# A change to a kernel

A Trainium2 kernel in raw Bass. Each change is traced through the code before it is run; then its result is given, and at the end why.

## The inputs

From the reference program:

~~~python
D_MODEL = 1024
BATCH = 1
SEQ = 512
DEPTH = 1
D_G = D_MODEL // 4
N_GROUPS = 5
D_MIX = N_GROUPS * D_G
N_SUB = 4
HEAD_DIM = D_G // N_SUB
CONV_A = 3
CONV_D = 31
CHUNK = 128
POOL_WINDOWS = (2, 4, 8, 16)
MEM_LEN = 256
LN_EPS = 1e-5
DEEPNORM_ALPHA = (2.0 * DEPTH) ** 0.25
DEEPNORM_BETA = (8.0 * DEPTH) ** -0.25
SPLIT_SIZES = (D_G, D_G, D_G, D_G, D_G, D_G, D_G, D_G, D_G, D_MIX)
D_IN = sum(SPLIT_SIZES)
SPLIT_OFFSETS = tuple(int(o) for o in np.cumsum(SPLIT_SIZES)[:-1])
DEPTH_2 = 2
N_MIXERS = 2
N_MLSTM = (DEPTH_2 + 1) // 2
N_HGRN = DEPTH_2 // 2
CHUNK_2 = 64
M_HEADS = 8
M_DV = D_MODEL // M_HEADS
M_DQK = M_DV // 2
M_QK = M_HEADS * M_DQK
M_V = M_HEADS * M_DV
M_PROJ = 2 * M_QK + 2 * M_V + 2 * M_HEADS
CONV_K = 4
IGATE_CAP = 15.0
HG_EXPAND = 128
HG_HEADS = D_MODEL // HG_EXPAND
HG_DK = HG_EXPAND
HG_DV = D_MODEL // HG_HEADS
HG_PROJ = 2 * HG_HEADS * HG_DK + 2 * D_MODEL
D_FF = 2816
N_EXPERTS = 8
TOP_K = 2
D_FF_EXPERT = D_FF // 2
EPS = 1e-6
NEG = -1e30
def setup_inputs(seed=0):
    out = dict(first_inputs(seed))
    for name, value in second_inputs(seed + 1).items():
        if name != "x":
            out[name + "_2"] = value
    return out
def setup_inputs(seed=0):
    import zlib
    import numpy as np
    out = dict(_drawn_inputs(seed))
    spreads = {}
    factors = {'mem': 3.363,
     'sg_ln_g': 8.0,
     'sg_ln_b': 8.0,
     'sg_b': 4.582,
     'pool_scale': 3.612,
     'cc_dw_b': 8.0,
     'cc_ln_g': 6.406,
     'cc_ln_b': 6.761,
     'w_kv': 3.581,
     'norm1_w_2': 5.624,
     'norm2_w_2': 3.582,
     'final_norm_w_2': 8.894,
     'm_i_bias_2': 8.0,
     'm_conv_b_2': 55.938,
     'm_norm_w_2': 8.0,
     'h_norm_w_2': 8.0}
    for name, (base, spread) in spreads.items():
        noise = np.random.default_rng([zlib.crc32(name.encode()), seed]).standard_normal(out[name].shape)
        drawn = base * np.exp(spread * noise) if base else spread * noise
        out[name] = __import__('jax').numpy.asarray(drawn.astype(out[name].dtype))
    for name, factor in factors.items():
        out[name] = (out[name] * factor).astype(out[name].dtype)
    return out
~~~

## The kernel

This version passes the check below. Parts that the changes do not touch are left out, as marked.

~~~python
import itertools
from contextlib import ExitStack
import concourse.bass as bass
from concourse import mybir
F32 = mybir.dt.float32
U32 = mybir.dt.uint32
ALU = mybir.AluOpType
ACT = mybir.ActivationFunctionType
AX = mybir.AxisListType.X
P = 128
S = 512
ST = S // P
D = 1024
KD = D // P
DG = 256
# ... lines 16 to 19 left out
FFE = FF // 2
KF = FF // P
KE = FFE // P
EXPERTS = 8
ALPHA = 2.0 ** 0.25
SLOTS = 8
SLOT = 11 * P
BANKS = 4
BIG = 1e30
COND = 1024
CHUNKS = 4
CAP = 192
CAPS = (CAP, 192, 160, 160, 144, 128, 128, 128)
FIRST = tuple(sum(CAPS[:r]) for r in range(EXPERTS))
GATHERS = -(-sum(CAPS) // P)
ROWS = GATHERS * P
# ... lines 36 to 54 left out
        self.sem, self.n = sem, 0
    def on(self, eng):
        def step(ins):
            self.n += 1
            ins.then_inc(self.sem, 1)
            eng.wait_ge(self.sem, self.n)
            return ins
        return step
class Stream:
    def __init__(self):
        self.uses, self.last, self.done = [0] * SLOTS, [0] * SLOTS, 0
# ... lines 66 to 68 left out
        plan.n, plan.kt, plan.dram, plan.base = n, kt, dram, base
        plan.done = self.done
# ... lines 71 to 83 left out
def rows(i, n):
    return slice(i * n, (i + 1) * n)
# ... lines 86 to 89 left out
        self.X = sb("x_res", [P, KD, S])
        self.HN = sb("x_norm", [P, KD, S])
        self.A = sb("act", [P, 32, S])
        self.W = sb("work", [P, 18, S])
        self.ring = sb("ring", [P, SLOTS, SLOT])
# ... lines 95 to 98 left out
        self.ones1024 = sb("ones1024", [P, P])
        self.ones = sb("ones", [P, P])
        self.lvl = sb("lvl", [P, 8, P], U32)
        self.more = sb("more", [P, 2, S])
# ... lines 103 to 127 left out
        self.ps = ctx.enter_context(nc.psum_tensor("banks", [P, 8, S], F32))
        self.loaded = [self.sem(f"slot{s}_loaded") for s in range(SLOTS)]
        self.blocks_done = self.sem("blocks_done")
        self.evac = self.sem("blocks_out")
        self.vlink, self.alink, self.glink = (Link(self.sem(n)) for n in ("dve_step", "act_step", "pool_step"))
# ... lines 133 to 140 left out
        self.stored = self.sem("stored")
        self.products, self.partials, self.combined, self.inputs, self.added = (self.sem("pair_" + n) for n in (
            "products", "partials", "weights_combined", "inputs_combined", "parts_added"))
# ... lines 144 to 151 left out
    def c(self, name):
        a, b = CCOL[name]
        return self.cst[:, a:b]
def load_first(m, sp, plan, last=SLOTS, first=0):
# ... lines 156 to 180 left out
    def one(b, s, use, block=block):
# ... lines 182 to 224 left out
        last = m.nc.tensor.matmul(out, lhs(k), rhs(k), start=(k == 0 and not onto), stop=(k == n - 1),
                                  skip_group_check=onto)
# ... lines 227 to 234 left out
def combine_inputs(m, eng, engine, act, sums, base, only=None):
# ... lines 236 to 238 left out
    if only in (None, S3):
        made(a11, a21, s3, ALU.subtract, S3)
    if only in (None, S1):
        made(a21, a22, s1, ALU.add, S1)
    if only in (None, S2):
        made(s1, a11, s2, ALU.subtract, S2)
    if only in (None, S4):
        made(a12, s2, s4, ALU.subtract, S4)
class Pairs:
    def __init__(self, m, plan, first, n, act, sums, banks, by_pool, tokens=(), sets=None):
        self.m, self.plan, self.first, self.n, self.act, self.sums, self.banks = m, plan, first, n, act, sums, banks
# ... lines 250 to 257 left out
        part = lambda q, i: m.ring[:, 4 * q + 2 * i:4 * q + 2 * i + 2, D + 2 * P:D + 3 * P]
# ... lines 259 to 389 left out
    def add(self, eng, j, which, to):
        m = self.m
        r1, r2, r3 = self.banks(j)
        a, b = to
        engine = m.nc.gpsimd if self.by_pool else m.nc.vector
        made = lambda out, x, y: give(eng, engine.tensor_tensor(self.halves(out), x, y, ALU.add), m.added,
                                      self.added_no(j, which))
        if which == C11:
            if self.by_pool:
                eng.wait_ge(m.partials, self.partial_no(j, self.OF_2))
                made(a[:, LO], self.halves(a[:, LO]), self.of_1)
            else:
                eng.wait_ge(m.products, self.product_no(j, P2))
                eng.wait_ge(m.partials, self.partial_no(j, self.OF_1))
                made(a[:, LO], self.halves(r3), self.of_1)
        elif which == C22:
            eng.wait_ge(m.partials, self.partial_no(j, self.OF_165))
            made(b[:, HI], self.halves(b[:, HI]), self.of_7)
        else:
            if self.by_pool:
                eng.wait_ge(m.partials, self.partial_no(j, self.OF_74))
                made(a[:, HI], self.halves(a[:, HI]), self.of_16)
            else:
                eng.wait_ge(m.products, self.product_no(j, P4))
                made(a[:, HI], self.halves(r2), self.of_16)
class Norm:
    def __init__(self, m, v, ones, sq, std, eps, centred, waits=True, bank=4):
# ... lines 417 to 420 left out
        self.v, self.ones, self.sq, self.std, self.eps, self.bank = v, ones, sq, std, eps, bank
# ... lines 422 to 429 left out
        bank, nt = m.ps[:, self.bank, :], self.n
# ... lines 431 to 436 left out
        bank = m.ps[:, self.bank + 1, :]
# ... lines 438 to 443 left out
    def square(self, m, act):
        if self.mean_k:
            act.wait_ge(m.norm_cent, self.mean_k)
        elif self.in_k:
            act.wait_ge(m.norm_in, self.in_k)
        m.nc.scalar.activation(self.sq, self.v, ACT.Square).then_inc(m.norm_sq, 1)
    def root(self, m, act, load=True):
        if load:
            m.nc.scalar.preload_act_table_set("natural_log_exp_and_others")
        act.wait_ge(m.norm_var, self.k)
        m.alink.on(act)(m.nc.scalar.activation(self.std, m.ps[:, self.bank + 1, :], ACT.Ln, bias=self.eps))
        m.nc.scalar.activation(self.std, self.std, ACT.Exp, scale=-0.5).then_inc(m.norm_std, 1)
# ... lines 456 to 463 left out
    def invert(self, m, dve):
        dve.wait_ge(m.norm_std, self.k)
    def spread(self, n=None):
        return self.std.unsqueeze(1).broadcast_to([P, n or self.n, S])
class TokenNorm:
    def __init__(self, m, layer, half, spread=True, sums=True):
        m.rms += sums
        m.rms_spreads += spread
        self.i, self.base, self.sums = m.rms, (m.rms - 1) * KD, (m.rms - 1) * (KD - 1)
        self.spread_n, self.scaled = m.rms_spreads, (m.rms_spreads - 1) * KD
        self.scale, self.shift = scale_of(m, layer, half), shift_of(m, layer, half)
        self.sq = m.W[:, 8:10, :]
        self.acc = m.W[:, 10, :]
        self.std, self.inv = m.small[:, 40:40 + ST], m.small[:, 44:44 + ST]
        self.bank = 6
    def square(self, m, act, k, x, bias=0.0):
        if k >= 2:
            act.wait_ge(m.rms_sum, self.sums + k - 1)
        m.nc.scalar.activation(self.acc if k == 0 else self.sq[:, k % 2, :], x, ACT.Square,
                               bias=bias).then_inc(m.rms_sq, 1)
    def add(self, m, pool, k):
        pool.wait_ge(m.rms_sq, self.base + k + 1)
        if k:
            pool.wait_ge(m.rms_sum, self.sums + k)
            m.nc.gpsimd.tensor_tensor(self.acc, self.acc, self.sq[:, k % 2, :], ALU.add).then_inc(m.rms_sum, 1)
        else:
            pool.sem_inc(m.rms_sum, 1)
    def stat(self, m, pe, parts):
        for n, (part, sem, count) in enumerate(parts):
            pe.wait_ge(sem, count)
            for t in range(ST):
                last = m.nc.tensor.matmul(m.ps[:, self.bank, t:t + 1], part[:, rows(t, P)], m.ones1024[:, 0:1],
                                          start=(n == 0 and t == 0), stop=(n == len(parts) - 1 and t == ST - 1))
        last.then_inc(m.rms_stat, 1)
# ... lines 498 to 500 left out
    def root(self, m, act):
        act.wait_ge(m.rms_stat, self.i)
        m.nc.scalar.activation(self.std, m.ps[:, self.bank, 0:ST], ACT.Sqrt, bias=m.c("eps6")).then_inc(m.rms_std, 1)
    def invert(self, m, dve):
        dve.wait_ge(m.rms_std, self.i)
        m.nc.vector.reciprocal(self.inv, self.std).then_inc(m.rms_inv, 1)
    def spread(self, m, pe):
        pe.wait_ge(m.rms_inv, self.i)
        for t in range(ST):
            last = m.nc.tensor.matmul(m.ps[:, 7, rows(t, P)], self.inv[:, t:t + 1].broadcast_to([P, P]), m.c("ident"),
                                      start=True, stop=True)
        last.then_inc(m.rms_spread, 1)
    def scale_tiles(self, m, dve):
        dve.wait_ge(m.rms_spread, self.spread_n)
        for k in range(KD):
            m.nc.vector.scalar_tensor_tensor(m.HN[:, k, :], m.X[:, k, :], self.scale(k), m.ps[:, 7, :], ALU.mult,
                                             ALU.mult).then_inc(m.rms_half, 1)
# ... lines 518 to 524 left out
def give(eng, ins, sem, count, by=1):
    ins.then_inc(sem, by)
    eng.wait_ge(sem, count)
DA, DGT, XC, XA, BA, CA, V, U, Q, GATE = 0, 2, 4, 6, 8, 10, 12, 14, 16, 18
YA, YB, YC, YD, YE = 0, 2, 4, 6, 8
# ... lines 530 to 534 left out
GROUPS, FIRST_GROUPS, EARLY_GROUPS, FIRST_CHUNKS, FFN_CHUNKS = 12 * D // COND, 3, 5, 4, 3
# ... lines 536 to 545 left out
        to = layer * 48 + half * 24 + 8
# ... lines 547 to 550 left out
        last = m.nc.tensor.matmul(m.ps[:, bank, c * 8 + j:c * 8 + j + 1], sums[:, rows(j, P)], m.ones[:, 0:1],
                                  start=True, stop=True)
    return last
def stage_first(m, a):
    nc, A, W, ps = m.nc, m.A, m.W, m.ps
# ... lines 556 to 560 left out
    sums = m.first_sums = wide(m.spare[:])
# ... lines 562 to 582 left out
    stat = lambda h, i: m.small[:, 16 * (h % 2) + 4 * i:16 * (h % 2) + 4 * i + 4]
# ... lines 584 to 741 left out
            def spread(c):
                pe.wait_ge(m.acc_ready, c + 1)
                spread_group(m, sums, 6, 0).then_inc(m.acc_done, 1)
# ... lines 745 to 926 left out
            def scale(j):
                for i in range(2):
                    h = 2 * j + i
                    dve.wait_ge(probs, h + 1)
                    step(nc.vector.reciprocal(ri(h), rs(h)))
                    give(dve, nc.vector.tensor_tensor(prob[i], prob[i],
                                                      ri(h).unsqueeze(2).broadcast_to([P, ST, MEM]), ALU.mult),
                         probs_scaled, h + 1)
# ... lines 935 to 1030 left out
    nc, X, W, A, ps = m.nc, m.X, m.W, m.A, m.ps
# ... lines 1032 to 1034 left out
    sums = [wide(A[:, 2 * i:2 * i + 2, :]) for i in range(CHUNKS, CHUNKS + EARLY_GROUPS - FIRST_GROUPS)]
# ... lines 1036 to 1038 left out
    sq, gsq = A[:, 12:14, :], A[:, 14:16, :]
    sq_sum, gsq_sum, xg_sum, xgb_sum, x_sum, total = (A[:, 16 + i, :] for i in range(6))
# ... lines 1041 to 1043 left out
    part, mean_g2, mean_gb, mean_b2 = cols[:, 32:35], cols[:, 36:37], cols[:, 37:38], cols[:, 38:39]
# ... lines 1045 to 1049 left out
    square, var, root, inv, shifted, first, cross, power = (small(i) for i in range(8))
    order = [2, 0, 3, 1, 4, 5, 6, 7]
    chunk_in, loaded_before = m.chunk_in, FIRST_GROUPS * KD // FIRST_CHUNKS
    summed, centred, squared, added, stat, spread_in, rooted, inverse, m.ln_rows, m.ln_biased = (
        m.sem("ln_" + n) for n in ("summed", "centred", "squared", "squares_added", "stat", "variance", "std", "inverse",
                                   "rows", "biased"))
# ... lines 1056 to 1135 left out
            def spread(bank, values):
                for t in range(ST):
                    last = nc.tensor.matmul(ps[:, bank, rows(t, P)], values[:, t:t + 1].broadcast_to([P, P]),
                                            m.c("ident"), start=True, stop=True)
                return last
# ... lines 1141 to 1274 left out
        last = m.nc.tensor.matmul(m.ps[:, b % BANKS, :], m.ring[:, s, rows(k, P)], act_in[:, k, :], start=(k == 0),
                                  stop=(k == kt - 1))
# ... lines 1277 to 1283 left out
def stage_m(m):
    nc, A, W, ps = m.nc, m.A, m.W, m.ps
# ... lines 1286 to 1308 left out
    with nc.Block() as block:
# ... lines 1310 to 1397 left out
        def _(act):
# ... lines 1399 to 1411 left out
            for k in range(KD):
# ... lines 1413 to 1417 left out
                nc.scalar.activation(m.HN[:, k, :], m.HN[:, k, :], ACT.Identity,
                                     bias=norm_in.shift(k)).then_inc(m.hn_ready, 1)
# ... lines 1420 to 1457 left out
        def _(pool):
# ... lines 1459 to 1467 left out
            def add_keys(h):
# ... lines 1469 to 1471 left out
                total, p = key_sum[:, h % 2, :], probs[h % 2]
# ... lines 1473 to 1576 left out
def stage_ffn(m):
    nc, A, W, X, HN, ps = m.nc, m.A, m.W, m.X, m.HN, m.ps
    up, down = m.plans["ffn_up"], m.plans["ffn_down"]
# ... lines 1580 to 1591 left out
    sums = [flat(A[:, 28 + 2 * i:30 + 2 * i, :]) for i in range(2)]
# ... lines 1593 to 1597 left out
    norm_out.sq, norm_out.acc = m.spare[:], work[:, 3 * a_dn:3 * a_dn + S]
    late, per = GROUPS - EARLY_GROUPS, 3
    pairs, outs = KF, KD // 2
    last = pairs - 1
# ... lines 1602 to 1611 left out
    bank = lambda j, i: ps[:, 3 * (j % 2) + i, 0:HALF]
    with nc.Block() as block:
# ... lines 1614 to 1769 left out
        def _(dve):
# ... lines 1771 to 1828 left out
            def add(d, half, value, done=0):
                x = X[:, d, half]
                made = nc.vector.scalar_tensor_tensor(x, value, gate(d), x, ALU.mult, ALU.add)
                if done:
                    give(dve, made, m.evac, down.done + done, 2)
                else:
                    step(made)
            for i in range(outs):
# ... lines 1837 to 1848 left out
                dve.wait_ge(m.blocks_done, down.done + 4 * i + 4)
# ... lines 1850 to 1862 left out
CROSS = [(0, 1), (2, 3), (1, 2), (1, 3), (0, 2), (0, 3)]
# ... lines 1864 to 1874 left out
def stage_h(m):
    nc, A, W, ps = m.nc, m.A, m.W, m.ps
# ... lines 1877 to 1881 left out
    lb_in, lb_exp, log_in, log_out, b_ready = (m.sem("h_" + n) for n in (
        "lb_in", "lb_exp", "log_in", "logs", "sums"))
    t_ready, e_ready, q_ready, k_ready, level_done, level_out, edge_in, cross_in, cross_done, cross_out, \
        head_done, head_out, scored, score_out, score_turned = (m.sem("hh_" + n) for n in (
# ... lines 1886 to 1893 left out
    late = lambda t, j: t.rearrange("p (n c) -> p n c", c=2 ** j)[:, :, 2 ** (j - 1):]
# ... lines 1895 to 1916 left out
    with nc.Block() as block:
# ... lines 1918 to 1923 left out
        def _(pe):
            by_feature = by_features(m, m.HN, KD)
            def project(kind, h):
# ... lines 1927 to 1932 left out
                make(ps[:, b % 2, :], m.ring[:, s, :]).then_inc(m.blocks_done, 1)
            def values(h):
# ... lines 1935 to 1939 left out
                for t in range(ST):
                    parts = [(t, atts[h % 2][:, t, :])] + [(s, cross[:, i, :]) for i, (s, tt) in enumerate(CROSS)
# ... lines 1942 to 1955 left out
            for h in range(HEADS):
                for j in range(LEVELS):
# ... lines 1958 to 1976 left out
                    width = P // 2 if j else P
# ... lines 1978 to 1999 left out
            for b in range(4, out.n):
                pe.wait_ge(m.evac, out.done + b - BANKS + 1)
# ... lines 2002 to 2019 left out
        def _(act):
            step = m.alink.on(act)
            def take(kind, h):
                act.wait_ge(m.blocks_done, out_of(kind, h))
# ... lines 2024 to 2029 left out
            def take_pair(j):
                (kind_a, h_a), (kind_b, h_b) = H_PAIRS[j]
                a, b = tiles(j)
                act.wait_ge(m.blocks_done, pairs.blocks_no(j))
                act.wait_ge(m.added, pairs.added_no(j, C21))
                if kind_b == "v":
                    nc.scalar.activation(b[:, LO], pairs.banks(j)[0], ACT.Copy).then_inc(m.evac, 2)
# ... lines 2037 to 2068 left out
            def edges(h):
                b = b_of(h)
                step(nc.scalar.activation(eq[:, P:], b[:, P:], ACT.Exp))
                for t in range(ST - 1):
                    last = nc.scalar.activation(ek[:, rows(t, P)], b[:, rows(t, P)], ACT.Exp, scale=-1.0,
                                                bias=b[:, (t + 1) * P - 1:(t + 1) * P])
# ... lines 2075 to 2184 left out
        def _(dve):
# ... lines 2186 to 2193 left out
            def sums(h):
# ... lines 2195 to 2226 left out
            def add(h, j):
                which = {P2: C11, P5: C22, P4: C21}
                for n, i in beside(h, j):
                    if i + 1 in which:
                        pairs.add(dve, n, which[i + 1], tiles(n))
# ... lines 2232 to 2285 left out
def stage_moe(m, a):
    nc, A, W, ps = m.nc, m.A, m.W, m.ps
    norm, final = m.norm_after["h_out"], m.norm_after["moe"]
    gate2 = gate_of(m, 1, 1)
# ... lines 2290 to 2293 left out
    logits, l2, eq, one1, one2, both, place = (tok(i) for i in range(7))
# ... lines 2295 to 2306 left out
    exp_in, exp_out, chosen, placed, first_slots, ids, tables, scattered, row_ready, row_out, row_stored, x0_made, \
        x0_out = (m.sem("r_" + n) for n in (
            "exp_in", "exp", "chosen", "ranks", "first_slots", "ids", "tables", "scattered", "row_turned", "row_out",
            "row_stored", "first_inputs", "first_inputs_out"))
    up, down = 2 * KE, KD
    total = up + down
    done = m.stream.done
    used = [len(range(s, total, SLOTS)) for s in range(SLOTS)]
    uses = list(m.stream.uses)
    per_pass = EXPERTS * total
# ... lines 2317 to 2320 left out
    order = m.sem("e_order")
# ... lines 2322 to 2327 left out
    hid = flat[:, KD * ROWS:KD * ROWS + KE * CAP].rearrange("p (k c) -> p k c", c=CAP)
    yT = flat[:, KD * ROWS + KE * CAP:KD * ROWS + (KE + KD) * CAP].rearrange("p (k c) -> p k c", c=CAP)
    rows_of = lambda r: out_rows[r % 2][0].rearrange("p a c -> p (a c)")
    silu_t = [W[:, 16 + i, 0:CAP] for i in range(2)]
    out_rows = [(m.HN[:, 4 * i:4 * i + 2, :], m.HN[:, 4 * i + 2:4 * i + 4, :]) for i in range(2)]
# ... lines 2333 to 2340 stand in the diff
    final.bank = again.bank = 4
# ... lines 2342 to 2347 stand in the diff
    early_at = over_at + 1 + EXPERTS
    late_at = early_at + 2 * ST
    added_early = lambda d: max(1, 2 * d)
    added_last = lambda d: min(2 * d + 3, 2 * KD)
    idx_in, turned, turned_out, silu, y_turned, y_copied = (
        m.sem("e_" + n) for n in ("rows_in", "turned", "turned_out", "silu", "y_turned", "y_copied"))
    y_stored = [m.sem(f"e_y_stored{i}") for i in range(2)]
    stored = [sum(16 * parts[q] for q in range(i, EXPERTS, 2)) for i in range(2)]
    unstored = [16 * (i == last_rank % 2) for i in range(2)]
    slots_in, slots_turned, slots_out, early_turned, last_mixed, added, mixed = (m.sem("e_" + n) for n in (
        "last_slots", "last_slots_turned", "last_slots_out", "early_turned", "last_mixed", "added", "early_mixed"))
    got_sem = [m.sem(f"e_gathered{i}") for i in range(BUFS)]
    def passes(eng, body, finish=None, between=(), late=None):
        body(0)
        if finish:
            finish()
        eng.wait_ge(tables, 1)
        n = eng.value_load(too_many, min_val=0, max_val=S)
        with eng.If(n > 0):
            for sem, count in between:
                eng.wait_ge(sem, count)
            if between:
                eng.sem_inc(order, 1)
            with eng.Fori(1, PASSES) as p:
                body(p)
            if late:
                late()
# ... lines 2375 to 2380 left out
    with nc.Block() as block:
        @block.gpsimd
        def _(pool):
# ... lines 2384 to 2392 left out
            def body(p):
                if not first_pass(p):
                    for i in range(2):
                        pool.wait_ge(y_stored[i], stored_by(i, p))
# ... lines 2397 to 2411 left out
                pool.wait_ge(tables, 2)
                for i in range(2):
# ... lines 2414 to 2420 stand in the diff
                    for j in range(2):
                        c = at + j * ST + t
# ... lines 2423 to 2425 left out
            def late():
                pool.wait_ge(turned, PASSES * GATHERS - 1)
                for i in range(2):
# ... lines 2429 to 2435 stand in the diff
            def body(p):
                with sp.Fori(0, EXPERTS) as r:
                    e = sp.value_load(m.table[0:1, bass.ds(r + (over_at + 1), 1)], min_val=0, max_val=EXPERTS - 1)
                    for b in range(total):
                        s = b % SLOTS
                        prev = b - SLOTS if b >= SLOTS else (used[s] - 1) * SLOTS + s - total
                        sp.wait_ge(m.blocks_done, p * per_pass + r * total + (done + prev + 1))
                        src = a["w_moe_up"][e * up + b] if b < up else a["w_moe_down"][e * down + (b - up)]
                        w = D if b < up else FFE
                        sp.dma_start(m.ring[:, s, 0:w], src).then_inc(m.loaded[s], 16)
            def store(norm):
                for k in range(KD):
                    sp.wait_ge(m.rms_half, norm.scaled + k + 1)
                    sp.dma_start(a["out"][:, k, :], m.HN[:, k, :]).then_inc(m.stored, 16)
            def late():
                store(again)
                sp.wait_ge(m.stored, 2 * 16 * KD)
            passes(sp, body, lambda: store(final), [(m.stored, 16 * KD)], late)
            sp.wait_ge(m.stored, 16 * KD)
        @block.tensor
        def _(pe):
# ... lines 2457 to 2466 left out
            nc.tensor.matmul(ps[:, 5, 0:(ST + 1) * EXPERTS], m.c("before"), both_of(ST + 1), start=True, stop=False)
# ... lines 2468 to 2482 left out
            def body(p):
# ... lines 2484 to 2492 left out
                def turn_result(r):
                    pe.wait_ge(m.evac, p * per_pass + (r * total + done + total))
# ... lines 2495 to 2503 stand in the diff
                    pe.wait_ge(y_copied, p * copies)
                    pe.sem_inc(order, 1)
                    for i in range(need[0]):
                        turn(i)
                for r in range(EXPERTS):
                    base, cap = r * total + done, CAPS[r]
# ... lines 2510 to 2514 left out
                    closing = first_pass(p) and r == last_rank
                    if closing:
                        turn_slots()
                    for b in range(total):
                        s = b % SLOTS
                        if b == 4 and 0 < r <= turned_ranks:
                            turn_result(r - 1)
                        if closing and b >= up:
# ... lines 2523 to 2529 stand in the diff
                            pe.wait_ge(m.evac, p * per_pass + (base + up))
                            pe.sem_inc(order, 1)
                        pe.wait_ge(m.loaded[s], p * (16 * used[s] * EXPERTS) + 16 * (uses[s] + r * used[s] + b // SLOTS + 1))
# ... lines 2533 to 2538 stand in the diff
                            w, act = m.ring[:, s, rows(k, P)], (xT[:, k, FIRST[r]:FIRST[r] + cap] if b < up else
                                                                hid[:, k, 0:cap])
                            if b >= up and r >= turned_ranks:
                                w, act = act, w
                            last = nc.tensor.matmul(ps[:, b % BANKS, 0:cap], w, act, start=(k == 0),
# ... lines 2544 to 2551 stand in the diff
                    last = nc.tensor.transpose(ps[:, 6, rows(t, P)], last_slots[:, rows(t, P)], m.c("ident"))
                last.then_inc(slots_turned, 1)
            def turn_early(d):
                if d >= 2:
                    pe.wait_ge(added, added_early(d - 2))
# ... lines 2557 to 2560 left out
            def mix_last(d):
                pe.wait_ge(slots_out, 1)
                if d >= 2:
                    pe.wait_ge(added, added_last(d - 2))
# ... lines 2565 to 2570 stand in the diff
                pe.wait_ge(turned_out, PASSES * GATHERS - 1)
                pe.wait_ge(mixed, 2 * ST)
                for k in range(KD):
# ... lines 2574 to 2586 stand in the diff
            for t in range(ST):
                act.wait_ge(row_ready, t + 1)
                give(act, nc.scalar.activation(x_rows[:, t, :].rearrange("p (a c) -> p a c", c=S),
                                               ps[:, 2 * (t % 2):2 * (t % 2) + 2, :], ACT.Copy,
                                               scale=norm.inv[:, t:t + 1]), row_out, t + 1)
                act.dma_start(m.d_rows[rows(t, P), :], x_rows[:, t, :]).then_inc(row_stored, 16)
            for k in range(KD):
                act.wait_ge(x0_made, k + 1)
                nc.scalar.activation(xT[:, k, 0:CAP], ps[:, x0_banks[k % len(x0_banks)], 0:CAP], ACT.Identity,
                                     bias=norm.shift(k), scale=norm.scale(k)).then_inc(x0_out, 1)
            act.wait_ge(exp_in, 1)
            give(act, nc.scalar.activation(w2, w2, ACT.Exp), exp_out, 1)
            def body(p):
                def take_turned(i):
                    act.wait_ge(turned, p * GATHERS + i)
                    pair = 4 + 2 * (i % 2)
                    for k in range(KD):
                        last = nc.scalar.activation(xT[:, k, rows(i, P)], ps[:, pair + k // 4, rows(k % 4, P)],
# ... lines 2605 to 2620 stand in the diff
                def result_rows(at, n):
                    return m.d_first[at:at + n, :] if first_pass(p) else m.d_result[bass.ds((p - 1) * ROWS + at, n), :]
                def store(r, main):
                    act.dma_start(result_rows(FIRST[r], P),
                                  main.rearrange("p a c -> p (a c)")).then_inc(y_stored[r % 2], 16)
# ... lines 2626 to 2628 left out
                for r in range(EXPERTS):
                    base, cap = r * total + done, CAPS[r]
                    closing = first_pass(p) and r == last_rank
                    for j in range(KE):
                        if j == 2 and 0 < r <= turned_ranks:
                            take_result(r - 1)
                        if j == 2 and closing:
                            act.wait_ge(slots_turned, 1)
                            nc.scalar.activation(slots_last, ps[:, 6, :], ACT.Copy).then_inc(slots_out, 1)
                        act.wait_ge(m.blocks_done, p * per_pass + (base + 2 * j + 1))
                        act.wait_ge(m.evac, p * per_pass + (base + max(2 * (j - 1), 0)))
                        nc.scalar.activation(silu_t[j % 2][:, 0:cap], ps[:, 2 * j % BANKS, 0:cap],
                                             ACT.Silu).then_inc(silu, 1)
# ... lines 2642 to 2663 stand in the diff
                    if r >= turned_ranks:
                        act.wait_ge(m.evac, p * per_pass + (base + total))
                        store(r, out_rows[r % 2][0])
                for i in range(2):
                    act.wait_ge(y_stored[i], p * stored[i] + (stored[i] - unstored[i]))
                act.sem_inc(order, 1)
# ... lines 2670 to 2682 stand in the diff
            def best(l, top, one):
                step(nc.vector.tensor_reduce(top, l, AX, ALU.max))
# ... lines 2685 to 2753 left out
            for t in range(ST):
                to = last_slots[:, rows(t, P)]
                step(nc.vector.tensor_scalar(to, m.slot_no[:, 0:P], moved[:, t:t + 1], w1[:, t:t + 1], ALU.is_equal,
# ... lines 2757 to 2759 left out
                last = nc.vector.tensor_tensor(to, to, other_slots, ALU.add)
# ... lines 2761 to 2770 left out
            def add(k, bank, count):
                give(dve, nc.vector.scalar_tensor_tensor(m.X[:, k, :], ps[:, bank, :], gate2(k), m.X[:, k, :],
                                                         ALU.mult, ALU.add), added, count)
            def add_early(d):
                dve.wait_ge(early_turned, d + 1)
                add(d, 4 + d % 2, added_early(d))
# ... lines 2777 to 2794 stand in the diff
                for r in range(EXPERTS):
                    base, cap = r * total + done, CAPS[r]
                    closing = first_pass(p) and r == last_rank
                    for j in range(KE):
                        dve.wait_ge(silu, p * (KE * EXPERTS) + (r * KE + j + 1))
                        dve.wait_ge(m.blocks_done, p * per_pass + (base + 2 * j + 2))
                        nc.vector.tensor_tensor(hid[:, j, 0:cap], silu_t[j % 2][:, 0:cap],
                                                ps[:, (2 * j + 1) % BANKS, 0:cap], ALU.mult).then_inc(m.evac, 2)
                        if closing and 4 <= j < 4 + ST:
                            mix(j - 4, 1)
                    if closing:
                        add_early(0)
# ... lines 2807 to 2816 stand in the diff
        m = Chip(nc, ctx)
        m.stream, m.cond_w = Stream(), a["cond_w"]
# ... lines 2819 to 2821 left out
        m.norm_after = {name: TokenNorm(m, *which) for name, which in (
            ("out", (0, 0, True, False)), ("m_out", (0, 1)), ("ffn_down", (1, 0)), ("h_out", (1, 1, False)),
            ("moe", (1, 1)), ("late", (1, 1)))}
# ... lines 2825 to 2835 left out
def lay_out(np, i):
# ... lines 2837 to 2867 left out
    m_in, up = i["m_w_in_2"][0], 2 * HEADS
# ... lines 2869 to 2880 left out
    down = i["ffn_w_down_2"][0].reshape(2, KE, P, KD, P).transpose(3, 0, 2, 1, 4)
# ... lines 2882 to 2898 left out
~~~

## The check

Each version is built for the chip and then run in the instruction-level simulator with its race detector on. The run must end, and the outputs must be finite and agree with the reference within bounds. A version can fail by a data race, a semaphore race, a deadlock, NaN or inf, wrong values, a read of memory that it has not written, or a refusal by the build. The simulator fills memory that was never written with NaN and refuses most reads of bytes that still belong to an earlier tile.

## Change 1, to the kernel above

~~~diff
--- before.py
+++ after.py
@@ -2333,8 +2333,18 @@
     need = [-(-(FIRST[r] + CAPS[r]) // P) for r in range(EXPERTS)]
     last_rank, blank = EXPERTS - 1, sum(CAPS)
     turned_ranks = sum(cap > P for cap in CAPS)
-    copies = 2 * turned_ranks
-    parts = [2 if cap > P else 1 for cap in CAPS]
+    tail_groups, tails = [], m.more[:].rearrange("p a c -> p (a c)").rearrange("p (k c) -> p k c", c=P)
+    for r in range(turned_ranks):
+        if not tail_groups or sum(CAPS[q] - P for q in tail_groups[-1] + [r]) > P:
+            tail_groups.append([])
+        tail_groups[-1].append(r)
+    group_of = {r: group for group in tail_groups for r in group}
+    tail_at = {r: sum(CAPS[q] - P for q in group if q < r) for r, group in group_of.items()}
+    closes_group = lambda r: group_of[r][-1] == r
+    copies_until = lambda r: r + 1 + sum(group[-1] <= r for group in tail_groups)
+    copies = copies_until(turned_ranks - 1)
+    parts = [1 + (len(group_of[r]) if r < turned_ranks and closes_group(r) else 0) for r in range(EXPERTS)]
+    pair_bank = lambda b: (up + (b - up) // 2) % BANKS
     after = KD * ROWS + KE * CAP
     again = m.norm_after["late"]
     final.scale = again.scale = lambda k: m.p("final", k)
@@ -2342,6 +2352,7 @@
     final.sq = again.sq = flat[:, after:after + 2 * S].rearrange("p (a c) -> p a c", c=S)
     final.acc = again.acc = flat[:, after + 2 * S:after + 3 * S]
     after += KD * CAP
+    inverse, mix_banks, stat_banks = final.sq[:, 0, :], (7, 5), (4, 6)
     last_slots, slots_last = flat[:, after:after + S], flat[:, after + S:after + 2 * S]
     other_slots = flat[:, after + 2 * S:after + 2 * S + P]
     of_choice, moved, in_range = m.small[:, 3 * ST:5 * ST], m.small[:, 48:48 + 2 * ST], m.small[:, 28:28 + 2 * ST]
@@ -2414,7 +2425,7 @@
                     pool.wait_ge(y_stored[i], stored[i] - unstored[i])
                 pool.sem_inc(order, 1)
                 gather(m.d_first, early_at)
-                for k in range(KD - 2):
+                for k in range(KD - 1):
                     final.add(m, pool, k)
             def gather(table, at):
                 for t in range(ST):
@@ -2429,7 +2440,7 @@
                     pool.wait_ge(y_stored[i], PASSES * stored[i] - unstored[i])
                 pool.sem_inc(order, 1)
                 gather(m.d_result, late_at)
-            passes(pool, body, between=[(added, 2 * KD)], late=late)
+            passes(pool, body, between=[(added, 2 * KD + 1)], late=late)
         @block.sync
         def _(sp):
             sp.wait_ge(ids, 1)
@@ -2495,9 +2506,9 @@
                     pe.wait_ge(turned_out, p * GATHERS + (need[min(r + 1, EXPERTS - 1)] - 1))
                     for k in range(KD):
                         last = nc.tensor.transpose(ps[:, 4 + k // 4, rows(k % 4, P)], yT[:, k, 0:P], m.c("ident"))
-                    tail = CAPS[r] - P
-                    for k in range(KD if tail else 0):
-                        last = nc.tensor.transpose(ps[0:tail, 6 + k // 4, rows(k % 4, P)], yT[:, k, P:CAPS[r]],
+                    width = tail_at[r] + CAPS[r] - P
+                    for k in range(KD if closes_group(r) else 0):
+                        last = nc.tensor.transpose(ps[0:width, 6 + k // 4, rows(k % 4, P)], tails[:, k, 0:width],
                                                    m.c("ident"))
                     last.then_inc(y_turned, 1)
                 if not first_pass(p):
@@ -2523,7 +2534,7 @@
                             turn_early(b - up)
                         if b == up:
                             if 0 < r <= turned_ranks:
-                                pe.wait_ge(y_copied, p * copies + 2 * r)
+                                pe.wait_ge(y_copied, p * copies + copies_until(r - 1))
                                 pe.sem_inc(order, 1)
                             for i in tiles_beside(p, r):
                                 turn(i)
@@ -2533,6 +2544,10 @@
                         prev = b - BANKS if b >= BANKS else max(range(b, total, BANKS)) - total
                         pe.wait_ge(m.evac, p * per_pass + (base + prev + 1))
                         kt = KD if b < up else KE
+                        if b >= up and r >= turned_ranks and not closing:
+                            if (b - up) % 2:
+                                rows_pair(p, r, b - 1)
+                            continue
                         for k in range(kt):
                             if closing and b > up and k == kt // 2:
                                 mix_last(b - up - 1)
@@ -2544,8 +2559,16 @@
                                                     stop=(k == kt - 1))
                         last.then_inc(m.blocks_done, 1)
                     if closing:
-                        mix_last(KD - 1)
+                        mix_half(0)
+                        mix_half(1)
                         return
+            def rows_pair(p, r, b):
+                s = b % SLOTS
+                for k in range(KE):
+                    last = nc.tensor.matmul(ps[:, pair_bank(b), 0:2 * P].rearrange("p (a c) -> p a c", c=P),
+                                            hid[:, k, 0:P], m.ring[:, s:s + 2, rows(k, P)], start=(k == 0),
+                                            stop=(k == KE - 1))
+                last.then_inc(m.blocks_done, 2)
             def turn_slots():
                 pe.wait_ge(slots_in, 1)
                 for t in range(ST):
@@ -2565,6 +2588,13 @@
                 pe.wait_ge(m.evac, last_rank * total + done + up + d + 1)
                 nc.tensor.matmul(ps[:, 6 + d % 2, :], rows_of(last_rank)[:, rows(d, P)], slots_last, start=True,
                                  stop=True).then_inc(last_mixed, 1)
+            def mix_half(i):
+                d = KD - 1
+                pe.wait_ge(added, added_early(d) if i else added_last(d - 2))
+                if i == 0:
+                    pe.wait_ge(m.evac, last_rank * total + done + total)
+                nc.tensor.matmul(ps[:, mix_banks[i], rows(i, DG)], rows_of(last_rank)[:, rows(d, P)],
+                                 slots_last[:, rows(i, DG)], start=True, stop=True).then_inc(last_mixed, 1)
             def late():
                 pe.wait_ge(m.evac, PASSES * per_pass + done)
                 pe.wait_ge(y_copied, PASSES * copies)
@@ -2574,13 +2604,18 @@
                     for t in range(ST):
                         last = nc.tensor.transpose(ps[:, k, rows(t, P)], got[2 * t][:, rows(k, P)], m.c("ident"))
                 last.then_inc(early_turned, 1)
-                again.stat(m, pe, [(part, added, 3 * KD + 1) for part in (again.acc, again.sq[:, 0, :], again.sq[:, 1, :])])
+                again.stat(m, pe, [(part, added, 3 * KD + 2) for part in (again.acc, again.sq[:, 0, :], again.sq[:, 1, :])])
                 again.spread(m, pe)
             def finish():
-                final.stat(m, pe, [(final.acc, m.rms_sum, final.sums + KD - 2),
-                                   (final.sq[:, 0, :], m.rms_sq, final.base + KD - 1),
-                                   (final.sq[:, 1, :], m.rms_sq, final.base + KD)])
-                final.spread(m, pe)
+                pe.wait_ge(m.rms_sum, final.sums + KD - 1)
+                pe.wait_ge(added, added_last(KD - 2))
+                for i in range(2):
+                    nc.tensor.matmul(ps[:, stat_banks[i], rows(i, DG)], m.ones1024[:], final.acc[:, rows(i, DG)],
+                                     start=True, stop=False)
+                for i, sem in ((0, m.rms_spread), (1, m.rms_stat)):
+                    pe.wait_ge(m.rms_sq, final.base + KD + i)
+                    nc.tensor.matmul(ps[:, stat_banks[i], rows(i, DG)], m.ones1024[:],
+                                     final.sq[:, (KD - 1) % 2, rows(i, DG)], start=False, stop=True).then_inc(sem, 1)
             passes(pe, body, finish, [(m.rms_half, final.scaled + KD)], late)
         @block.scalar
         def _(act):
@@ -2605,16 +2640,19 @@
                                                     ACT.Identity, bias=norm.shift(k), scale=norm.scale(k))
                     last.then_inc(turned_out, 1)
                 def take_result(r):
-                    tail = CAPS[r] - P
+                    width = tail_at[r] + CAPS[r] - P
                     act.wait_ge(y_turned, p * turned_ranks + (r + 1))
                     rows_free(r)
                     main, rest = out_rows[r % 2]
                     nc.scalar.activation(main, ps[:, 4:6, :], ACT.Copy).then_inc(y_copied, 1)
-                    nc.scalar.activation(rest[0:tail], ps[0:tail, 6:8, :], ACT.Copy).then_inc(y_copied, 1)
-                    act.wait_ge(y_copied, p * copies + 2 * (r + 1))
+                    if closes_group(r):
+                        nc.scalar.activation(rest[0:width], ps[0:width, 6:8, :], ACT.Copy).then_inc(y_copied, 1)
+                    act.wait_ge(y_copied, p * copies + copies_until(r))
                     store(r, main)
-                    act.dma_start(result_rows(FIRST[r] + P, tail),
-                                  rest[0:tail].rearrange("p a c -> p (a c)")).then_inc(y_stored[r % 2], 16)
+                    for q in group_of[r] if closes_group(r) else ():
+                        tail = CAPS[q] - P
+                        act.dma_start(result_rows(FIRST[q] + P, tail), rest[tail_at[q]:tail_at[q] + tail].rearrange(
+                            "p a c -> p (a c)")).then_inc(y_stored[r % 2], 16)
                 def rows_free(r):
                     if not first_pass(p) or r >= 2:
                         act.wait_ge(y_stored[r % 2], stored_by(r % 2, p) + sum(16 * parts[q] for q in range(r % 2, r, 2)))
@@ -2642,22 +2680,31 @@
                     for i in tiles_beside(p, r):
                         take_turned(i)
                     if closing:
-                        nc.scalar.preload_act_table(ACT.Sqrt)
-                    for d in range(down):
+                        nc.scalar.preload_act_table_set("natural_log_exp_and_others")
+                    if r >= turned_ranks and not closing:
+                        rows_free(r)
+                        for b in range(up, total, 2):
+                            act.wait_ge(m.blocks_done, p * per_pass + (base + b + 2))
+                            nc.scalar.activation(rows_of(r)[:, rows((b - up) // 2, 2 * P)], ps[:, pair_bank(b), 0:2 * P],
+                                                 ACT.Copy).then_inc(m.evac, 2)
+                    for d in range(down - closing) if r < turned_ranks or closing else ():
                         b = up + d
+                        if closing and d:
+                            square(d - 1)
                         act.wait_ge(m.blocks_done, p * per_pass + (base + b + 1))
                         if r < turned_ranks:
-                            to = yT[:, d, 0:cap]
+                            to = yT[:, d, 0:P]
+                            nc.scalar.activation(tails[:, d, tail_at[r]:tail_at[r] + cap - P], ps[:, b % BANKS, P:cap],
+                                                 ACT.Copy)
                         else:
                             to = rows_of(r)[:, rows(d, P)]
                             if d == 0:
                                 rows_free(r)
-                        nc.scalar.activation(to, ps[:, b % BANKS, 0:cap], ACT.Copy).then_inc(m.evac, 1)
-                        if closing and d >= 2:
-                            square(d - 2)
+                        nc.scalar.activation(to, ps[:, b % BANKS, 0:P], ACT.Copy).then_inc(m.evac, 1)
                     if closing:
                         square(KD - 2)
-                        square(KD - 1)
+                        for i in range(2):
+                            square_half(i)
                         for i in range(2):
                             act.wait_ge(y_stored[i], stored[i] - unstored[i])
                         return
@@ -2670,13 +2717,27 @@
             def square(k):
                 act.wait_ge(added, added_last(k))
                 final.square(m, act, k, m.X[:, k, :])
+            def square_half(i):
+                act.wait_ge(added, added_last(KD - 1) + i)
+                if i == 0:
+                    act.wait_ge(m.rms_sum, final.sums + KD - 2)
+                nc.scalar.activation(final.sq[:, (KD - 1) % 2, rows(i, DG)], m.X[:, KD - 1, rows(i, DG)],
+                                     ACT.Square).then_inc(m.rms_sq, 1)
+            def inverse_root():
+                for i, sem, n in ((0, m.rms_spread, final.spread_n), (1, m.rms_stat, final.i)):
+                    act.wait_ge(sem, n)
+                    m.alink.on(act)(nc.scalar.activation(inverse[:, rows(i, DG)], ps[:, stat_banks[i], rows(i, DG)],
+                                                         ACT.Ln, bias=m.c("eps6")))
+                for i, sem in ((0, m.rms_inv), (1, m.rms_std)):
+                    nc.scalar.activation(inverse[:, rows(i, DG)], inverse[:, rows(i, DG)], ACT.Exp,
+                                         scale=-0.5).then_inc(sem, 1)
             def late():
-                act.wait_ge(added, 3 * KD)
+                act.wait_ge(added, 3 * KD + 1)
                 nc.scalar.activation(flat[:, 0:KD * S], m.X[:].rearrange("p a c -> p (a c)"),
                                      ACT.Square).then_inc(m.rms_sq, 1)
                 again.root(m, act)
-            passes(act, body, lambda: final.root(m, act),
-                   [(added, 2 * KD), (m.rms_sum, final.sums + KD - 2), (m.stored, 16 * KD)], late)
+            passes(act, body, inverse_root,
+                   [(added, 2 * KD + 1), (m.rms_sum, final.sums + KD - 1), (m.stored, 16 * KD)], late)
         @block.vector
         def _(dve):
             step = m.vlink.on(dve)
@@ -2777,18 +2838,23 @@
             def add_last(d):
                 dve.wait_ge(last_mixed, d + 1)
                 add(d, 6 + d % 2, added_last(d))
+            def add_half(i):
+                d = KD - 1
+                dve.wait_ge(last_mixed, d + 1 + i)
+                nc.vector.scalar_tensor_tensor(m.X[:, d, rows(i, DG)], ps[:, mix_banks[i], rows(i, DG)], gate2(d),
+                                               m.X[:, d, rows(i, DG)], ALU.mult, ALU.add).then_inc(added, 1)
             def late():
                 for t in range(ST):
                     mix(t, 2)
                 dve.wait_ge(early_turned, KD + 1)
                 for k in range(KD):
-                    add(k, k, 2 * KD + k + 1)
+                    add(k, k, 2 * KD + k + 2)
                 squares = flat[:, 0:KD * S].rearrange("p (a c) -> p a c", c=S)
-                dve.wait_ge(m.rms_sq, final.base + KD + 1)
+                dve.wait_ge(m.rms_sq, final.base + KD + 2)
                 step(nc.vector.tensor_tensor(final.acc, squares[:, 0, :], squares[:, 1, :], ALU.add))
                 for k in range(2, KD - 2):
                     step(nc.vector.tensor_tensor(final.acc, final.acc, squares[:, k, :], ALU.add))
-                give(dve, nc.vector.tensor_copy(final.sq, squares[:, KD - 2:KD, :]), added, 3 * KD + 1)
+                give(dve, nc.vector.tensor_copy(final.sq, squares[:, KD - 2:KD, :]), added, 3 * KD + 2)
                 again.invert(m, dve)
                 again.scale_tiles(m, dve)
             def body(p):
@@ -2807,10 +2873,17 @@
                         for d in range(1, KD):
                             add_early(d)
                             add_last(d - 1)
-                        add_last(KD - 1)
+                        dve.wait_ge(m.blocks_done, base + total)
+                        nc.vector.tensor_copy(rows_of(r)[:, rows(KD - 1, P)],
+                                              ps[:, (total - 1) % BANKS, 0:P]).then_inc(m.evac, 1)
+                        add_half(0)
+                        add_half(1)
             def finish():
-                final.invert(m, dve)
-                final.scale_tiles(m, dve)
+                dve.wait_ge(m.rms_inv, final.i)
+                dve.wait_ge(m.rms_std, final.i)
+                for k in range(KD):
+                    nc.vector.scalar_tensor_tensor(m.HN[:, k, :], m.X[:, k, :], final.scale(k), inverse, ALU.mult,
+                                                   ALU.mult).then_inc(m.rms_half, 1)
             passes(dve, body, finish, late=late)
 def program(nc, a):
     with ExitStack() as ctx:
~~~

### Trace

1. The hunks in order.
- Setup: `tail_groups`, `tails` (a view of `m.more`), `tail_at`, `closes_group`, `copies_until`, `copies`, `parts`, `pair_bank`.
- `inverse` = `final.sq[:, 0, :]`, `mix_banks` (7, 5), `stat_banks` (4, 6).
- Pool: the early loop makes KD-1 adds, and the `added` gate becomes 2·KD+1.
- PE: tails transposed per group, `y_copied` counts, `rows_pair` for ranks without a tail, `mix_half`, statistics as a ones matmul.
- ACT: `take_result`, paired evacuation, squares one step earlier, `square_half`, `inverse_root`.
- DVE: `add_half`, evacuation of the last block, new `finish`, `added` counts up by one.

2. Constants. CAPS = (192,192,160,160,144,128,128,128), so `turned_ranks` = 5. Tails are 64, 64, 32, 32, 16. Group [0,1] totals 128; adding 32 exceeds 128. Group [2,3,4] totals 80. `tail_at` = 0, 64, 0, 32, 64. `copies_until` = 1, 3, 4, 5, 7, so `copies` = 7. `take_result` makes one main copy per rank and one rest copy at ranks 1 and 4, which is 7. `parts` = [1,3,1,1,4,1,1,1]: rank 1 stores one main and two tails, rank 4 one main and three tails. The sums by parity are 16·(1+1+4+1) = 112 and 16·(3+1+1+1) = 96. Both agree with the stores issued.

3. `tails`: `m.more` is [P,2,512], viewed as [P,8,128]. The largest write is rank 1 at 64:128, rank 4 at 64:80. Is another user of `m.more` live? Its other uses are left out. Within the code, transposes of a closing group read columns 0:width, written by every rank in the group. PSUM output is partitions 0:width starting at 0, and the store reads partitions starting at 64 or 32 by DMA, which is not an engine operand.

4. Are `tails` reads ordered after their writes? `turn_result(r)` waits `m.evac` at r·total+done+total. The tail copy has no increment of its own, but the following ACT copy of the same d increments evac on completion. The Trainium skill's PSUM page calls ScalarE's queue strict FIFO, so the later copy's completion stands behind the tail copy's. The earlier ranks' tails precede by further ACT work. Does rank 2's tail write at column 0 overtake rank 1's transposes? Rank 2's down blocks on ACT follow `take_result(1)` at j == 2, which waits `y_turned` = 2, given after those transposes. Next pass rank 0 follows `take_result(4)` likewise. This closes both directions.

5. `rest` rows. `rest` of parity 1 is written at r=1, parity 0 at r=4; `rows_free(r)` precedes both. For r=4 it waits the sum of parts of ranks 0, 2 = 32, all previous stores from that parity. The tail store waits `y_copied` ≥ `copies_until(r)`, covering both copies. PE bank release: at b == up of rank r it waits `copies_until(r-1)` before turning into 4–7. At r=5 it is 7, all copies.

6. Pair evacuation, ranks 5 and 6 in the first pass, 5–7 later (`closing` is first pass and `last_rank`, unless the left-out assignment of `last_rank` differs; it is 7). up = 2·KE = 22, total = 30. Blocks 22..29; pairs start at 22, 24, 26, 28; `pair_bank` = (22+i)%4 = 2, 3, 0, 1. Ring slots: b%8 = 6, 0, 2, 4, so `s:s+2` stays within 8. Block b's `loaded` wait sits before the `continue`, as does slot b−1's; both waits run before `rows_pair`. Output 2P fp32 columns is 1 KiB in one bank.

7. Is each pair bank free? At block b the wait is evac ≥ base+(b−4)+1. Pair 22 uses bank 2, last used by up block 18; block 23 waits base+20, covering 18. Pair 24 uses bank 3, last used by 19 and 23's normal place is replaced; block 25 waits evac base+22, all up blocks. Pair 26, bank 0, last block 20; covered. Pair 28, bank 1, last block 21; covered. Evac increments by 2 per pair: at block 27 the wait is base+24, which pair 22's copy gives, and at block 29, base+26. No deadlock.

8. The next rank begins: block 0 has prev = max(range(0,30,4))−30 = 28−30 = −2, so evac ≥ base−1, where base is the new rank's. Increments come in twos, so that is all of the previous rank. Block 1: range(1,30,4) ends at 29, prev −1, waits base. Block 2: range(2,..) ends at 26, prev −4, waits base−3, but it follows block 0's wait. Bank conflicts close, since pair 28 in bank 1 is evacuated first. The SP reuse waits `blocks_done`, incremented by 2 after the pair's last matmul; both slots are read by it. The hidden buffer is read until pair 28; DVE's next hid write waits `blocks_done` of the next rank, after it. `p * per_pass` still has 30 per rank.

9. ACT for pairs: `rows_of(r)[:, rows(i,256)]` covers i=0..3, 1024 columns. `store` waits evac base+30. For rank 7 in the first pass, `closing` returns earlier, so no store; `unstored` = 16 for parity 1 agrees with 96−16.

10. Closing. ACT evacuates d=0..6; DVE evacuates d=7 with bank 29%4 = 1. Does evac count stay ordered? DVE waits `blocks_done` base+30, but ACT's copy of d=6 may not have finished. DVE comes after `add_last(6)`, which waits `last_mixed` 7, and mix 6 waits evac ≥ ...+up+7. All seven ACT increments precede it. `dve.wait_ge(m.blocks_done, base + total)` lacks p, correct in pass 0. Does PE reach block 29 first? At b=29 PE runs `mix_last(6)` in the k loop, then finishes. Fine. The evac wait for block 29 is base+26, satisfied by ACT's d=3.

11. `added` numbering: `added_early(d)` = 1,2,4,…,14; `added_last(d)` = 3,5,…,15, min(17,16)=16 for d=7. Sequence: early0→1, early1→2, last0→3, … early7→14, last6→15. Halves give 16, 17. So 2·KD+1 = 17 agrees. `add_half` has no self wait; the two halves touch disjoint columns. Late adds: k+18, ending 25 = 3·KD+1; the copy gives 26. Consistent.

12. `mix_half(0)` writes bank 7 columns 0:256: waits `added` ≥ `added_last(5)` = 13, so bank 7's d=5 reader is done, and evac total. `mix_half(1)` writes bank 5 columns 256:512: waits `added` ≥ 14, early 7's read of 4+7%2 = 5. Halves use different banks, so PE writing 5 beside DVE reading 7 is safe. `last_mixed` reaches 8 and 9; `add_half` waits these.

13. Statistics banks 4 and 6. Bank 4 was early 6 (added 12), bank 6 was last 6 (added 15); `finish` waits 15. `start=True` in one bank, then `start=False` accumulates there. But squares: acc holds squares 0..6 after KD−1 adds (rms_sum = sums+7). Is KD−1 adds 7 increments? `add(0)` does a sem_inc, giving sums+1; add 6 gives sums+7. Yes. `TokenNorm.sums` allots KD−1 = 7 each; the following norm's base matches better than before.

14. `square_half` writes sq slot 1, columns by half: the previous user is square 5, consumed by add 5, which gives sums+6 = KD−2. Good. `rms_sq` counts base+8, base+9; `square(k)` for k≤6 gives base+7. PE waits base+8, base+9. `late` then gives base+10 = KD+2, agreeing. But `square_half(0)` waits `added` 16.

15. `inverse` is sq slot 0: who reads it last? Add 6 on Pool, with rms_sum sums+7, which PE waited before the stat; ACT sees it through `rms_spread`. The ACT writes follow. Semaphores: `final.spread_n`, `final.i` — each used once, and `again` then uses the next values. Does `again.square` use `rms_inv`, `rms_std`? `again.i` is one more; final gives one each. `eps6` inside Ln on mean square, Exp scale −0.5: the inverse root. `alink` waits both Lns before Exp. Fine.

16. DVE `finish` waits `rms_inv` and `rms_std`, then reads `inverse`, X and writes HN. HN holds out_rows; `rows_of(7)` = HN[:,4:6], read by mix halves on PE, complete before `added` 17 and stores in flight are waited on by ACT before returning. X written by the halves on the same DVE queue: `add_half(1)` ends before ACT square, transitively through the statistic. Does the DVE itself see it? ACT's `rms_std` follows PE, which follows `rms_sq` +9, which follows `added` 17.

17. HN tile reuse by stores: ACT waits y_stored before `inverse_root`, before DVE scales. Good. In `late`, final.acc and sq are written by DVE after `rms_half` gates; the tile `inverse` is read by DVE's own scale ops, and `flat` squares follow `added` 25 on ACT. DVE overwrites `final.sq` long after the scale ops of `finish`, and SP gates with `m.stored`. PE's `between` gate is `rms_half` = all scaled.

18. ACT tail and main copies of one bank against PE: next use of the bank waits evac, given by the second copy. Table preload before Silu? It comes after the last Silu; Copy and Square are cheap functions in every set by the Trainium skill's account of Copy.

19. Weighing. No fault was met. The riskiest accesses are the tail copies into `m.more`, closed by ACT order before evac and `y_turned`, and the split `mix_half` banks, closed by the `added` 13 and 14 waits. What remains is whether `m.more` has other data in hidden lines. The forecast is a pass.

Verdict before the run: it passes the check (chance of passing: 77 in 100).

### Result

The version passed the check.

## Why change 1 passed

A near version failed with a data race:

~~~text
PsumBankConflict: PSUM bank conflict (core 0): DVE READ(banks) and the earlier PE WRITE(banks) both use PSUM bank 7, partitions 0-31, and nothing orders them: the earlier instruction is PE instruction #5510 and engine DVE is only synchronized with PE instructions through #5509.
Prior Instruction I-14651 :  PE Matmult out=[dt.float32@banks_set+3840:[[4096, 128], [1, 256]]] in=[dt.float32@sb_act_set+14656:[[16384, 128], [1, 256]], dt.float32@sb_x_norm_set+2944:[[4096, 128], [1, 128]]] start_tensor_calc=True stop_tensor_calc=True tile_size=(128, 128) tile_position=(0, 0)  update:S[e_last_mixed]++1
[cut]
~~~

From that version to this one (the hunks that bear on the fault; 2 others are left out):

~~~diff
--- before.py
+++ after.py
@@ -2353,5 +2353,5 @@
     final.acc = again.acc = flat[:, after + 2 * S:after + 3 * S]
     after += KD * CAP
-    inverse = final.sq[:, 0, :]
+    inverse, mix_banks, stat_banks = final.sq[:, 0, :], (7, 5), (4, 6)
     last_slots, slots_last = flat[:, after:after + S], flat[:, after + S:after + 2 * S]
     other_slots = flat[:, after + 2 * S:after + 2 * S + P]
@@ -2591,8 +2591,8 @@
             def mix_half(i):
                 d = KD - 1
+                pe.wait_ge(added, added_early(d) if i else added_last(d - 2))
                 if i == 0:
-                    pe.wait_ge(added, added_last(d - 2))
                     pe.wait_ge(m.evac, last_rank * total + done + total)
-                nc.tensor.matmul(ps[:, 6 + d % 2, rows(i, DG)], rows_of(last_rank)[:, rows(d, P)],
+                nc.tensor.matmul(ps[:, mix_banks[i], rows(i, DG)], rows_of(last_rank)[:, rows(d, P)],
                                  slots_last[:, rows(i, DG)], start=True, stop=True).then_inc(last_mixed, 1)
             def late():
@@ -2839,5 +2842,5 @@
                 d = KD - 1
                 dve.wait_ge(last_mixed, d + 1 + i)
-                nc.vector.scalar_tensor_tensor(m.X[:, d, rows(i, DG)], ps[:, 6 + d % 2, rows(i, DG)], gate2(d),
+                nc.vector.scalar_tensor_tensor(m.X[:, d, rows(i, DG)], ps[:, mix_banks[i], rows(i, DG)], gate2(d),
                                                m.X[:, d, rows(i, DG)], ALU.mult, ALU.add).then_inc(added, 1)
             def late():
~~~

The easiest place to break was the split of the last mix into halves. PE writes the second half while DVE adds the first. `inverse, mix_banks, stat_banks = final.sq[:, 0, :], (7, 5), (4, 6)` gives the halves banks 7 and 5, so `add_half(0)` reads bank 7 beside a PE write to bank 5. The new wait, `added_early(d) if i else added_last(d - 2)`, frees both. Value 13 covers the d = 5 read of bank 7, and 14 covers the early d = 7 read of bank 5.

The near version put both halves in `6 + d % 2`, which is bank 7, and the second half waited on nothing of its own. Its message shows the PE write at offset 3840 = 7·512 + 256, 256 columns wide: the second half. DVE reads bank 7 synchronized only through #5509, likely the first half's matmul. `add_half(0)` waits `last_mixed` 8; only 9 covers the second.

The message gives the rule: an unordered pair of accesses by two engines in one bank and quadrant conflicts. The columns are disjoint, and the skill's PSUM page says disjoint columns of one bank and quadrant still collide. Chip behaviour of the near version: not run.

The trace in hindsight. The forecast was right. Step 12 decided it, with banks 7 and 5, waits 13 and 14, and `last_mixed` 8 and 9 all recounting correctly.

Step 6, "the left-out assignment of last_rank": it is printed, `last_rank, blank = EXPERTS - 1, sum(CAPS)`, so 7.

Step 18, "Copy and Square are cheap functions in every set": the ScalarE page names relu, copy, identity and abs as filler, not Square.

Step 13 checked banks 4 and 6 only for earlier users.

Step 3 left other users of `m.more` open, and step 19 kept that doubt. The run showed no conflict there in the simulator. Step 5 leaned on `rows_free`, which adds `stored_by`, whose definition is left out.

To carry over. When one PSUM result is split so that an engine reads the first part while TensorE writes the second, check that the parts lie in different banks, and that each new bank's previous reader is awaited.
